# A change to a kernel

A Trainium2 kernel in raw Bass. Each change is traced through the code before it is run; then its result is given, and at the end why.

## The inputs

From the reference program:

~~~python
D_MODEL = 1024
BATCH = 1
SEQ = 256
DEPTH = 2
HEAD_DIM = 64
ROPE_DIM = HEAD_DIM // 4
ROPE_THETA = 500000.0
NORM_EPS = 1e-6
Q_BLOCK = 128
A_HEADS = D_MODEL // 128
A_WIDTH = A_HEADS * HEAD_DIM
A_PATTERNS = ((128, 1), (512, 4), (2048, 16))
B_WIDTH = D_MODEL - A_WIDTH
B_GROUP = 16
B_GROUPS = B_WIDTH // B_GROUP
B_STATE = 64
DT_MIN = 1e-3
DT_MAX = 1e-1
C_HEADS = D_MODEL // HEAD_DIM
C_NOPE = HEAD_DIM - ROPE_DIM
C_VDIM = HEAD_DIM
C_LATENT = D_MODEL // 4
IDX_HEADS = 8
IDX_DIM = 64
TOPK_MAX = 256
C_SPLITS = (C_HEADS * ROPE_DIM, C_HEADS * C_NOPE, C_LATENT, ROPE_DIM, IDX_HEADS * IDX_DIM, IDX_DIM)
C_IN = sum(C_SPLITS) + IDX_HEADS
FF_DENSE = ((8 * D_MODEL // 3 + 127) // 128) * 128
N_EXPERTS = 8
TOP_K_EXPERTS = 2
FF_EXPERT = 7 * D_MODEL // 2
kernel_name = 'hybrid_dilated_s5_dsa_moe_adaln'
~~~

The reference program's inputs, by name, type and shape:

~~~text
x: float32 [1, 256, 1024]
c: float32 [1, 1024]
w_ada: float32 [2, 1024, 6144]
b_ada: float32 [2, 6144]
g_mix: float32 [2, 1024]
g_ffn: float32 [2, 1024]
g_final: float32 [1024]
e_w_in: float32 [1, 1024, 2048]
e_w_out: float32 [1, 1024, 1024]
s5_a_re: float32 [1, 32, 64]
s5_a_im: float32 [1, 32, 64]
s5_log_dt: float32 [1, 32]
s5_b_re: float32 [1, 32, 64, 16]
s5_b_im: float32 [1, 32, 64, 16]
s5_c_re: float32 [1, 32, 16, 64]
s5_c_im: float32 [1, 32, 16, 64]
s5_d: float32 [1, 32, 16]
s5_w_glu: float32 [1, 512, 512]
s5_b_glu: float32 [1, 512]
ff_w_gate: float32 [1, 1024, 2816]
ff_w_up: float32 [1, 1024, 2816]
ff_w_down: float32 [1, 2816, 1024]
o_w_in: float32 [1, 1024, 1880]
o_w_out: float32 [1, 1024, 1024]
mla_g_kv: float32 [1, 256]
mla_w_uk: float32 [1, 256, 16, 48]
mla_w_uv: float32 [1, 256, 16, 64]
moe_w_router: float32 [1, 1024, 8]
moe_b_router: float32 [1, 8]
moe_w_gate: float32 [1, 8, 1024, 3584]
moe_w_up: float32 [1, 8, 1024, 3584]
moe_w_down: float32 [1, 8, 3584, 1024]
~~~

## The kernel

This version passes the check below. Parts that the changes do not touch are left out, as marked.

~~~python
import numpy as np
from contextlib import ExitStack
import concourse.bass as bass
from concourse import mybir
F32 = mybir.dt.float32
F32R = mybir.dt.float32r
U32 = mybir.dt.uint32
I32 = mybir.dt.int32
ALU = mybir.AluOpType
ACT = mybir.ActivationFunctionType
AX = mybir.AxisListType
P = 128
D = 1024
S = 256
NT = S // P
KD = D // P
# ... lines 17 to 34 left out
E = 8
FE = 3584
MB = FE // 512
SLOT = 4096
CHUNK, NB = 1024, 4
NCI = 4
# ... lines 41 to 54 left out
C_IOTA = 3 * P
C_CNT = C_IOTA + S
C_NEG = C_CNT + KW
# ... lines 58 to 65 left out
def constants():
# ... lines 67 to 72 left out
    for t in range(NT):
# ... lines 74 to 76 left out
        c[:, C_CNT + a:C_CNT + b] = n
# ... lines 78 to 88 left out
class Places:
    def __init__(self, nc, base, size):
        self.nc, self.base, self.size = nc, base, size
    def at(self, name, offset, shape, dt=F32):
        assert offset + int(np.prod(shape[1:])) <= self.size, name
        return self.nc.alloc_sbuf_tensor_at(name, shape, dt, offset=self.base + 4 * offset)
class Steps:
    def __init__(self, eng, sem):
        self.eng, self.sem, self.n = eng, sem, 0
        self.reg, self.per, self.at = None, 0, 0
# ... lines 99 to 107 left out
    def enter(self, reg, first, per):
        self.reg, self.per, self.at = reg, per, self.n
        self.n -= first * per
    def leave(self, first, turns):
        assert self.n + first * self.per == self.at + self.per, (self.n, self.at, self.per)
        self.n = self.at + turns * self.per
        self.reg = None
def trunk(nc, A, out):
    ctx = ExitStack()
    with ctx:
        def sb(name, shape, dt=F32):
# ... lines 119 to 126 stand in the diff
        g_col = sb("g_col", [P, 4, KD])
        bias_rows = sb("bias_rows", [P, P])
        mod_a = sb("mod_a", [P, 2, KD])
        mod_b = sb("mod_b", [P, 2, KD])
        stat = sb("stat", [P, 32])
# ... lines 132 to 138 left out
        job_tab = sb("job_tab", [P, 3 * E], I32)
        AT_UT, AT_ADA, AT_WIDE, AT_WORK = 0, KD * S, KD * S + 6 * D, KD * S + 6 * D + 2 * SLOT
        WORK = 9600
        base = (nc.sbuf_base + 31) // 32 * 32
        arena = sb("arena", [P, AT_WORK + WORK])
        at = Places(nc, base, AT_WORK + WORK).at
        uT = at("uT", AT_UT, [P, KD, S])
        ada = at("ada", AT_ADA, [P, 6 * D])
        phase_buf = at("phase_buf", AT_WIDE, [P, 2, SLOT])
        work = at("work", AT_WORK, [P, WORK])
        ring_more = at("ring_more", AT_UT, [P, NS1 - NS0, SLOT])
        w_hi = at("w_hi", AT_WIDE, [P, NB, CHUNK], F32R)
        w_lo = at("w_lo", AT_WIDE + NB * CHUNK, [P, NB, CHUNK], F32R)
        ps = [ctx.enter_context(nc.psum_tensor(f"ps{i}", [P, 512], F32)) for i in range(8)]
# ... lines 153 to 158 left out
        def cos(t, heads):
            return cst[:, C_COS + t * HALF:C_COS + (t + 1) * HALF].unsqueeze(1).broadcast_to([P, heads, HALF])
        def sin(t, heads):
            return cst[:, C_SIN + t * HALF:C_SIN + (t + 1) * HALF].unsqueeze(1).broadcast_to([P, heads, HALF])
        class Region:
            def __init__(self, buf, size, at=0):
                self.buf, self.size, self.at = buf, size, at
            def take(self, *shape):
                n = int(np.prod(shape))
                a = self.buf[:, self.at:self.at + n]
                self.at += n
                assert self.at <= self.size, self.at
                if len(shape) == 1:
                    return a
                names = "abcd"[:len(shape)]
                return a.rearrange(f"p ({' '.join(names)}) -> p {' '.join(names)}",
                                   **{x: s for x, s in zip(names, shape)})
# ... lines 176 to 178 left out
        hn = W0.take(NT, D)
        qk_tok = hn
# ... lines 181 to 190 left out
        WA = Region(ada, 6 * D)
# ... lines 192 to 231 left out
        late_in = sem("late_in")
# ... lines 233 to 236 left out
        hi_ready, lo_ready, chunk_done = sem("hi_ready"), sem("lo_ready"), sem("chunk_done")
# ... lines 238 to 242 left out
        h_ready = sem("h_ready")
        rms_ready = sem("rms_ready")
        hn_ready = sem("hn_ready")
        hnT_done = sem("hnT_done")
# ... lines 247 to 277 left out
        experts_done = sem("experts_done")
        selT_ready = sem("selT_ready")
        y_sb_ready = sem("y_sb_ready")
        scatter_done = sem("scatter_done")
        scatter_added = sem("scatter_added")
# ... lines 283 to 288 stand in the diff
        AT_X = AT_WORK + W1.at
        kcat = W1.take(NT, C_HEADS, HD)
        ckvT = W1.take(2, S)
        qiT = W1.take(4, S)
        kiT = W1.take(S)
        score = W1.take(KW)
        assert W1.at >= NT * D + 2 * KD * S
        x_hi = at("x_hi", AT_X, [P, KD, S], F32R)
        x_lo = at("x_lo", AT_X + KD * S, [P, KD, S], F32R)
# ... lines 298 to 305 left out
        WA1 = Region(ada, 6 * D)
        qT1 = WA1.take(8, S)
        kT1 = WA1.take(8, S)
        v1 = WA1.take(NT, D)
        W2 = Region(work, WORK, NT * D + 2 * KD * S)
        mid = W2.take(NT, FW)
        AT_M = AT_WORK + W2.at
        mT_hi = at("mT_hi", AT_M, [P, NT, 3, P], F32R)
        mT_lo = at("mT_lo", AT_M + NT * 3 * P, [P, NT, 3, P], F32R)
        W2.take(2 * NT * 3 * P)
        W3 = Region(work, WORK, NT * D)
        e_hi = at("e_hi", AT_WORK + W3.at, [P, KD, P], F32R)
        e_lo = at("e_lo", AT_WORK + W3.at + KD * P, [P, KD, P], F32R)
        W3.take(2 * KD * P)
        eT_hi = at("eT_hi", AT_WORK + W3.at, [P, 2, 4, P], F32R)
        eT_lo = at("eT_lo", AT_WORK + W3.at + 2 * 4 * P, [P, 2, 4, P], F32R)
        W3.take(2 * 2 * 4 * P)
# ... lines 323 to 329 stand in the diff
        cur = W3.take(NT, 2)
        lg = W3.take(NT, E)
        top = W3.take(NT, E)
        rt = W3.take(NT, 48)
        possel = W3.take(NT, E + 1)
# ... lines 335 to 340 stand in the diff
        fills = [0] * NS1
        users = {"weights": 0, "ada": 0, "split": 0}
        last = [None] * NS1
        def slot_ap(s):
            return ring[:, s, :] if s < NS0 else ring_more[:, s - NS0, :]
# ... lines 346 to 362 left out
        def ada_item(layer, sec, half):
            a = sec * D + half * 512
            got = item(w_ada[layer, :, a:a + 512], KD, 512, "ada")
            ada_items.append((got, (layer * 6 + sec) * KD + half * 4))
        def e_in_item(i):
            return item(A["e_w_in"][0, :, i * 512:(i + 1) * 512], KD, 512, "weights")
# ... lines 369 to 374 left out
        glu_w = item(A["s5_w_glu"][0], 4, 512, "weights")
        e_out = [item(A["e_w_out"][0, :, i * 512:(i + 1) * 512], KD, 512, "weights") for i in range(2)]
        def ff_pieces(kind, b, slot):
            if kind in ("gate", "up"):
                return [(block_ap(slot, KD, FW), kp(A["ff_w_" + kind][0])[:, :, bass.ds(b * FW, FW)])]
            dst = block_ap(slot, 3, D)
            rows = A["ff_w_down"][0, bass.ds(b * FW, FW), :]
# ... lines 382 to 384 left out
        ff_slot = {k: (n_item[0] + j) % NS0 for j, k in enumerate(("gate", "up", "down"))}
# ... lines 386 to 396 left out
        ff_chunk = {k: NCI * j for j, k in enumerate(FFK)}
# ... lines 398 to 421 left out
        moe_c0 = users["split"]
# ... lines 423 to 427 left out
        NI = len(moe_items)
        assert NI % NS1 == 0
        PER = NI // NS1
        CE = NCI * NI
# ... lines 432 to 488 left out
        def _(sp):
            def load(entry):
                slot, pieces, before = entry
                if before is not None:
                    sp.wait_ge(used[before[0]], before[1])
                for dst, src in pieces:
                    sp.dma_start(dst, src).then_inc(fill[slot], 16)
            def small(name, src):
                at_, n = rows_at[name]
                sp.dma_start(vec_rows[at_:at_ + n, :], src.rearrange("o (k p) -> (o k) p", p=P)).then_inc(rows_in, 16)
            flat = lambda ap: ap.rearrange("o a b -> o (a b)")
            small("c", A["c"])
            small("a_re", flat(A["s5_a_re"]))
            small("a_im", flat(A["s5_a_im"]))
            sp.dma_start(bias_rows[0:BROWS, :], A["b_ada"].rearrange("l (k p) -> (l k) p", p=P)).then_inc(bias_in, 16)
            for e in static_before:
                load(e)
            def ff_load(k, b):
                for dst, src in ff_pieces(k, b - 1 if k == "down" else b, ff_slot[k]):
                    sp.dma_start(dst, src).then_inc(fill[ff_slot[k]], 16)
            for k in FFK:
                sp.wait_ge(used[ff_last1[k][0]], ff_last1[k][1])
                ff_load(k, 1)
            with sp.Fori(0, FB - 2) as i:
                for k in FFK:
                    sp.wait_ge(lo_ready, i * CB + (ff_chunks1 + ff_chunk[k] + NCI))
# ... lines 515 to 517 left out
            def moe_load(m, e):
                kind, b = moe_items[m]
                s = m % NS1
                if kind == "down":
                    src = A["moe_w_down"][0, bass.ds(e, 1), b * 512:(b + 1) * 512, :]
                    sp.dma_start(block_ap(s, 4, D), src.rearrange("e (k p) n -> p (e k) n", p=P)).then_inc(fill[s], 16)
                else:
                    src = A["moe_w_" + kind][0, bass.ds(e, 1), :, b * 512:(b + 1) * 512]
                    sp.dma_start(block_ap(s, KD, 512), src.rearrange("e (k p) n -> p (e k) n", p=P)).then_inc(fill[s], 16)
            for m in moe_order:
                sp.wait_ge(used[moe_last0[m][0]], moe_last0[m][1])
                moe_load(m, 0)
            sp.wait_ge(router_done, 1)
            for m in range(NS0, NS1):
                moe_load(m, 0)
            def moe_wait(m, e):
                sp.wait_ge(lo_ready, e * CE + (moe_c0 + NCI * (m - NS1 + 1)))
            with sp.Fori(0, E - 1) as e:
                for m in range(NS1, NI):
                    moe_wait(m, e)
                    moe_load(m, e)
                for m in range(NS1):
                    moe_wait(NI + m, e)
                    moe_load(m, e + 1)
            for m in range(NS1, NI):
# ... lines 543 to 549 stand in the diff
                        job = sp.value_load(job_tab[0:1, bass.ds(e + E, 1)], min_val=E, max_val=2 * E)
# ... lines 551 to 556 stand in the diff
        @block.gpsimd
        def _(pool):
            step = Steps(pool, pool_steps)
            par = lambda i: s5_p[:, i, :]
            def mul(o, a, b):
# ... lines 562 to 566 left out
            def sub(o, a, b):
                step.wait()
                return step(nc.gpsimd.tensor_tensor(o, a, b, ALU.subtract))
# ... lines 570 to 572 left out
            with nc.allow_non_contiguous_dma(reason="small parameters"):
                pool.dma_start(w_r[:, :, :], A["moe_w_router"][0].rearrange("(k p) e -> p k e", p=P)).then_inc(late_in, 16)
                pool.dma_start(b_r[:, :], A["moe_b_router"].broadcast_to([P, E])).then_inc(late_in, 16)
            with nc.allow_non_contiguous_dma(reason="small parameters"):
                for i, n in enumerate(("re", "im")):
                    pool.dma_start(c_in[:, i, :, :], A["s5_c_" + n].rearrange("o (t g) c p -> (g c) (o t) p", t=4)).then_inc(s5_in, 16)
                for i, n in enumerate(("re", "im")):
                    pool.dma_start(b_in[:, i, :, :], A["s5_b_" + n].rearrange("o (j g) p c -> (g p) (o j) c", g=2)).then_inc(s5_in, 16)
# ... lines 581 to 618 left out
            for n in range(NSMALL):
                m = 1 << n
                er = powers[:, n, 0, :].unsqueeze(2).broadcast_to([P, NCH, m])
                ei = powers[:, n, 1, :].unsqueeze(2).broadcast_to([P, NCH, m])
# ... lines 623 to 644 left out
            f = lambda i: par(i).unsqueeze(2).broadcast_to([P, NCH, C_S5])
            for i, (x, y, op) in enumerate(((0, 1, ALU.subtract), (1, 0, ALU.add))):
# ... lines 647 to 651 left out
            for j in range(NCH):
# ... lines 653 to 655 left out
                z = zbuf[:, j % 2]
                o = post[:, j % 2]
                if j == 0:
                    pool.wait_ge(phase_ready, 1)
                    pool.wait_ge(qkT_done, 4)
# ... lines 661 to 668 stand in the diff
            pending = [False]
            def release(w):
                if pending[0]:
                    w.then_inc(weights_used, 1)
                    pending[0] = False
            def mm3(o, xh, xl, wh, wl, start, stop):
                mm(o, xh, wh, start=start, stop=False)
                mm(o, xh, wl, start=False, stop=False)
                return mm(o, xl, wh, start=False, stop=stop)
# ... lines 678 to 680 left out
            def s5_transposes():
                pe.wait_ge(s5_pads, 8)
                pe.wait_ge(mod_ready, 1)
                for i, bank in enumerate((5, 6, 7, 4)):
                    pad = (b_pad, c_pad)[i // 2]
                    for t in range(4):
                        w = tr(ps[bank][:, t * P:(t + 1) * P], pad[:, i % 2, t, :])
                    w.then_inc(s5_padT, 1)
            def matvec(i, bank):
                (ap, got), row = ada_items[i]
                arrived(got)
                for k in range(KD):
                    j = 32 * (k % 4)
                    w = mm(ps[bank][j:j + 32, :], c_col[:, k:k + 1].broadcast_to([P, 32]), ap[:, k, :],
# ... lines 695 to 697 left out
                for q in range(4):
                    w = mm(ps[bank][0:32, q * P:(q + 1) * P], ident[0:BROWS, row + q:row + q + 1].broadcast_to([BROWS, 32]),
                           bias_rows[0:BROWS, :], start=False, stop=q == 3, tile_position=(0, 0))
                w.then_inc(ada_done, 1)
            def columns_of(i, part, bank, c):
                pe.wait_ge(part_ready, i + 1)
                for q in range(4):
                    w = mm(ps[bank][:, c + q:c + q + 1], part[:, q * P:(q + 1) * P], sel_col, start=True, stop=True)
                return w
            def gate_of(i, part, bank):
                pe.wait_ge(part_ready, i + 1)
                mm(ps[bank][:, :], sel_col.broadcast_to([P, P]), part, start=True, stop=True).then_inc(mod_summed, 1)
            def norm(n):
                for t in range(NT):
                    pe.wait_ge(hn_ready, NT * n + t + 1)
                    for k in range(KD):
                        c = (k % 2) * S + t * P
                        w = tr(ps[k // 2][:, c:c + P], hn[:, t, k * P:(k + 1) * P])
                        if t == 0 and k == 0:
                            release(w)
                        if t == NT - 1 and k % 2:
                            w.then_inc(hnT_done, 1)
            def arrived(got):
                pe.wait_ge(fill[got[0]], got[1])
            def project(w_item, n, banks, xT, waits=(), last_sem=None):
                ap, got = w_item
                arrived(got)
                for t in range(NT):
                    if waits:
                        pe.wait_ge(*waits[t])
                    for k in range(KD):
                        w = mm(ps[banks[t]][:, 0:n], xT[:, k, t * P:(t + 1) * P], ap[:, k, 0:n],
# ... lines 730 to 752 left out
            def weigh(n, v, hh, cat0):
# ... lines 754 to 763 left out
                mm(o[r, P:2 * P], v[:, 1, hc], p_[:, 2 * P:3 * P], start=False, stop=True).then_inc(o_done, 1)
# ... lines 765 to 869 left out
            def chunk_mm(q, c, outs, xh, xl, ks, rhs, n, first, final, signal=True):
                pe.wait_ge(lo_ready, q + 1)
# ... lines 872 to 892 left out
            def ff_down(q, u0, first, final):
                pe.wait_ge(midT_ready, u0 + 2)
                for c in range(NCI):
                    i = min(c, 2)
                    n = FT[i][1]
                    pe.wait_ge(lo_ready, q + c + 1)
# ... lines 899 to 926 left out
            pe.wait_ge(h_ready, 8)
# ... lines 928 to 976 left out
            for i in range(IH):
# ... lines 978 to 980 left out
                for t in range(NT):
                    w = mm(ps[i % 2][:, KOFF[t]:KOFF[t] + KEYS[t]], qiT[r, i // 2, t * P:(t + 1) * P], kiT[r, 0:KEYS[t]],
# ... lines 983 to 985 left out
            for i, src in enumerate((q_tok, kcat)):
# ... lines 987 to 1031 left out
            pe.wait_ge(late_in, 16 * 2)
            for t in range(NT):
                for k in range(KD):
                    w = mm(ps[4][:, t * E:(t + 1) * E], uT[:, k, t * P:(t + 1) * P], w_r[:, k, :],
# ... lines 1036 to 1040 left out
            mm(ps[5][:, 0:E], tri, member(0), start=True, stop=True)
            mm(ps[5][:, E:2 * E], tri, member(1), start=True, stop=False)
            mm(ps[5][:, E:2 * E], ones, member(0), start=False, stop=True)
            mm(ps[5][:, 2 * E:3 * E], ones, member(0), start=True, stop=False)
            mm(ps[5][:, 2 * E:3 * E], ones, member(1), start=False, stop=True).then_inc(pos_done, 1)
            def gather(g):
# ... lines 1047 to 1059 stand in the diff
            UF = FB * NT
            def expert(job, g, gather_next):
                def unit(b):
                    return job * MB + (UF + b)
                def chunks(kind, b):
                    return job * CE + (moe_c0 + NCI * moe_at[kind, b])
                def project(kind, b, bank):
                    for c in range(NCI):
                        chunk_mm(chunks(kind, b) + c, c, [ps[bank][:, :]], eh, el, (2 * c, 2 * c + 1), halves(512), 512,
# ... lines 1069 to 1074 left out
                def down(b, cs=range(NCI)):
                    pe.wait_ge(midT_ready, unit(b) + 1)
                    for c in cs:
                        pe.wait_ge(lo_ready, chunks("down", b) + (c + 1))
                        for half in range(2):
                            n = slice(half * 512, (half + 1) * 512)
# ... lines 1081 to 1104 left out
                down(MB - 2, (0, 1))
                transposes(MB - 1)
                down(MB - 2, (2, 3))
                down(MB - 1)
            def scatter(t, banks):
# ... lines 1110 to 1115 stand in the diff
            pe.wait_ge(tables_ready, 1)
            n_over = pe.value_load(job_tab[0:1, 2 * E:2 * E + 1], min_val=0, max_val=E)
            with pe.If(n_over > 0):
                with pe.Fori(0, E) as e:
                    n_e = pe.value_load(job_tab[0:1, bass.ds(e, 1)], min_val=0, max_val=S)
                    with pe.If(n_e > OVER):
                        job = pe.value_load(job_tab[0:1, bass.ds(e + E, 1)], min_val=E, max_val=2 * E)
# ... lines 1123 to 1125 left out
            pe.wait_ge(selT_ready, n_over + (E + 1))
            pe.wait_ge(y_sb_ready, n_over * 2 + (E * 2 + 2))
# ... lines 1128 to 1130 left out
        def _(act):
# ... lines 1132 to 1137 left out
            act.dma_start(ident, A["consts"][:, C_ID:C_ID + P]).then_inc(ident_in, 16)
            small("g_mix", A["g_mix"].rearrange("l (o d) -> o (l d)", o=1))
            small("g_ffn", A["g_ffn"].rearrange("l (o d) -> o (l d)", o=1))
            small("g_kv", A["mla_g_kv"])
            small("d", A["s5_d"].rearrange("o g c -> o (g c)"))
            small("b_glu", A["s5_b_glu"])
            act.dma_start(log_dt, A["s5_log_dt"].broadcast_to([P, G_S5])).then_inc(dt_in, 16)
            act.dma_start(h[:, :, :], x_tok).then_inc(x_in, 16)
            act.dma_start(cst[:, P:], A["consts"][:, P:]).then_inc(consts_in, 16)
# ... lines 1147 to 1149 left out
            fn(s5_p[:, LR:LI + 1, :], turned("a_re", 2 * NCH).rearrange("p (a j) -> p a j", a=2), ACT.Copy)
            fn(g_col[:, :, :], turned("g_mix", 4 * KD).rearrange("p (a k) -> p a k", a=4), ACT.Copy)
            fn(g_kv[:, :], turned("g_kv"), ACT.Copy)
            fn(s5_d[:, :], turned("d"), ACT.Copy)
            fn(s5_bg[:, :], turned("b_glu"), ACT.Copy, scale=0.5).then_inc(cols_ready, 1)
            act.wait_ge(dt_in, 16)
            for g in range(2):
                rows_g = slice(g * P_S5, (g + 1) * P_S5)
# ... lines 1158 to 1164 left out
            def pads():
                act.wait_ge(s5_in, 16 * 4)
                act.wait_ge(consts_in, 16)
                for i in range(2):
                    for g in range(2):
                        fn(c_pad[:, i, :, g * P_S5:(g + 1) * P_S5], c_in[:, i, :, :], ACT.Copy,
                           scale=cst[:, C_HM + g:C_HM + g + 1]).then_inc(s5_pads, 1)
                for i in range(2):
                    act.wait_ge(bbar_ready, i + 1)
                    for g in range(2):
                        rows_g = slice(g * P_S5, (g + 1) * P_S5)
                        fn(b_pad[rows_g, i, :, :].rearrange("p t (j x) -> p (t j) x", x=2 * C_S5)[:, :, g * C_S5:(g + 1) * C_S5],
                           b_bar[rows_g, i, :, :], ACT.Copy).then_inc(s5_pads, 1)
            def s5_weights():
                for i, (dst, scale) in enumerate(((s5_bT[:, 0], 1.0), (s5_bT[:, 1], 1.0), (s5_cT[:, 0], 1.0),
                                                  (s5_cT[:, 1], -1.0), (s5_cT[:, 2], -1.0))):
                    bank = ps[(5, 6, 7, 7, 4)[i]]
                    act.wait_ge(s5_padT, (1, 2, 3, 3, 4)[i])
                    fn(dst, bank[:, :].rearrange("p (t q) -> p t q", t=4), ACT.Copy, scale=scale).then_inc(s5_wT_ready, 1)
            def part_out(i, part, bank, summed=0):
# ... lines 1185 to 1187 left out
                fn(part, ps[bank][:, :], ACT.Copy).then_inc(part_ready, 1)
            def gate_out(row, half, bank, summed):
                act.wait_ge(mod_summed, summed)
                fn(gate_row[:, row, half * 512:(half + 1) * 512], ps[bank][:, :], ACT.Copy).then_inc(gate_ready, 1)
            def rms(src, junk, width, n):
# ... lines 1193 to 1196 left out
                fn(stat[:, 2:4], stat[:, 0:2], ACT.Sqrt, bias=eps[:, 0:1], scale=1.0 / width).then_inc(rms_ready, 1)
            def norm_stats(n):
                if n == 0:
                    act.wait_ge(x_in, 16)
                elif n < 4:
                    act.wait_ge(h_ready, 4 * n)
# ... lines 1203 to 1206 left out
            def norm_out(n):
                m = n % 2
                act.wait_ge(mod_ready, n + 1)
                for k in (0, 1, 4, 5):
                    act.wait_ge(hnT_done, 4 * n + k // 2 + 1)
                    fn(uT[:, k, :], ps[k // 2][:, (k % 2) * S:(k % 2 + 1) * S], ACT.Identity, scale=mod_a[:, m, k:k + 1],
                       bias=mod_b[:, m, k:k + 1]).then_inc(uT_ready, 1)
            def norm_hi(n):
                for k in range(KD):
                    act.wait_ge(uT_ready, KD * n + k + 1)
                    fn(x_hi[:, k, :], uT[:, k, :], ACT.Copy).then_inc(x_hi_ready, 1)
            def high(q, c, src, n=P):
# ... lines 1219 to 1221 left out
                fn(w, src, ACT.Copy).then_inc(hi_ready, 1)
# ... lines 1223 to 1241 left out
            def head_out(n, dst, pair):
                act.wait_ge(o_done, n + 1)
                fn(dst[:, pair, :], ps[4 + pair % 2][:, 0:S], ACT.Copy).then_inc(cat_ready, 1)
            def probsT_out(n):
# ... lines 1246 to 1248 left out
                fn(pT[:, n % 2, :], ps[2 + n % 2][:, 0:KW], ACT.Copy).then_inc(pT_ready, 1)
# ... lines 1250 to 1254 left out
            for i in range(4):
                act.wait_ge(proj_done, i + 1)
                t, a = i % 2, (i // 2) * 512
                fn(heads(qk_tok[:, t, a:a + 512], 8)[:, :, ROPE:], heads(ps[i][:, :], 8)[:, :, ROPE:],
                   ACT.Copy).then_inc(nope_done, 1)
            s5_weights()
            for t in range(NT):
                act.wait_ge(proj_done, 5 + t)
                fn(v_tok[:, t, :], ps[4 + t][:, :], ACT.Copy).then_inc(vs_ready, 1)
            for i in range(2):
                act.wait_ge(proj_done, 7 + i)
                fn(s_inT[:, 2 * i:2 * i + 2, :], ps[6 + i][:, :].rearrange("p (c s) -> p c s", c=2), ACT.Copy).then_inc(vs_ready, 1)
            for i, dst in ((1, qT), (3, kT)):
                act.wait_ge(qkT_done, i + 1)
                fn(dst[:, 2:4, :], ps[i][:, :].rearrange("p (c s) -> p c s", c=2), ACT.Copy).then_inc(qkT_ready, 1)
# ... lines 1270 to 1300 left out
            def midT_high(u0):
                for t in range(NT):
# ... lines 1303 to 1305 left out
                    fn(mT_hi[0:n, t, 2, :], ps[2 + t][0:n, 2 * P:3 * P], ACT.Copy).then_inc(midT_hi_ready, 1)
            norm_stats(1)
            act.wait_ge(h_ready, 4)
# ... lines 1309 to 1330 left out
            def evac(j):
                if j in (1, 2):
                    act.wait_ge(chunk_done, proj_end(j))
                    for t in range(NT):
                        fn(q_tok[:, t, 8 * j - 8:8 * j, ROPE:], heads(ps[2 * j + t][:, 0:384], 8), ACT.Copy).then_inc(nope_done, 1)
                if j == 3:
                    act.wait_ge(chunk_done, proj_end(j))
                    for t in range(NT):
                        fn(ckr[:, t, :], ps[6 + t][:, 0:LAT + ROPE], ACT.Copy).then_inc(nope_done, 1)
                if j == 4:
                    act.wait_ge(chunk_done, proj_end(j))
                    for t in range(NT):
                        fn(q_i[:, t, :, ROPE:], heads(ps[t][:, :], 8)[:, :, ROPE:], ACT.Copy).then_inc(nope_done, 1)
# ... lines 1344 to 1358 left out
            for i in range(4):
                t, half = i // 2, i % 2
                act.wait_ge(kv_done, i + 1)
                fn(kcat[:, t, 8 * half:8 * half + 8, ROPE:], heads(ps[4 + i][:, 0:384], 8), ACT.Copy).then_inc(kn_ready, 1)
            for i in range(2):
                act.wait_ge(idxT_done, i + 1)
                fn(qiT[:, 2 * i:2 * i + 2, :], ps[4 + i][:, :].rearrange("p (c s) -> p c s", c=2), ACT.Copy).then_inc(idxT_ready, 1)
# ... lines 1366 to 1370 left out
            for i in range(8):
                act.wait_ge(qkT_done, 5 + i)
                dst = (qT1, kT1)[i // 4]
                fn(dst[:, 2 * (i % 4):2 * (i % 4) + 2, :], ps[4 + i % 4][:, :].rearrange("p (c s) -> p c s", c=2),
                   ACT.Copy).then_inc(qkT_ready, 1)
# ... lines 1376 to 1384 left out
                if hh % 2 == 0:
                    part_out(16 + i, parts2[:, i % 2, :], 6, (0, 0, 8, 9, 10, 11, 12, 13)[i])
                probsT_out(n)
                if hh % 2 and i in (0, 1, 6, 7):
                    gate_out(i // 4, i % 2, 7, (8, 9, 0, 0, 0, 0, 14, 15)[i])
# ... lines 1390 to 1395 stand in the diff
            def slots_in(g):
                for i in range(2):
                    act.wait_ge(gather_done, g * 2 + (i + 1))
                    for k in range(4 * i, 4 * i + 4):
                        w = fn(x_e[:, k, :], ps[6 + i][:, (k % 4) * P:(k % 4 + 1) * P], ACT.Identity, scale=mod_a[:, 1, k:k + 1],
                               bias=mod_b[:, 1, k:k + 1])
                    w.then_inc(x_e_ready, 1)
            def slots_high(g):
                for i in range(2):
                    act.wait_ge(x_e_ready, g * 2 + (i + 1))
                    fn(e_hi[:, 4 * i:4 * i + 4, :], x_e[:, 4 * i:4 * i + 4, :], ACT.Copy).then_inc(e_hi_ready, 1)
            def expert(job, g, gather_next):
                def convert(kind, b, cs=range(NCI)):
                    m = moe_at[kind, b]
                    item_high(job * CE + (moe_c0 + NCI * m), m % NS1,
                              job * (16 * PER) + (moe_fill0[m % NS1] + 16 * (m // NS1 + 1)), moe_chunk, cs)
                def silu_of(b):
                    act.wait_ge(chunk_done, job * CE + (moe_c0 + NCI * (moe_at["gate", b] + 1)))
                    act.wait_ge(midT_done, job * MB + (UF + b))
                    fn(mid_e[:, :], ps[0][:, :], ACT.Silu).then_inc(silu_done, 1)
                def midT_high_of(b):
                    act.wait_ge(midT_done, job * MB + (UF + b + 1))
                    fn(eT_hi[:, b % 2, :, :], ps[2][:, :].rearrange("p (i t) -> p i t", i=4), ACT.Copy).then_inc(midT_hi_ready, 1)
# ... lines 1419 to 1434 left out
                if gather_next:
                    act.wait_ge(chunk_done, job * CE + (moe_c0 + NCI * (moe_at["up", MB - 1] + 1)))
# ... lines 1437 to 1443 left out
            with act.If(act.value_load(job_tab[0:1, 2 * E:2 * E + 1], min_val=0, max_val=E) > 0):
                with act.Fori(0, E) as e:
                    n_e = act.value_load(job_tab[0:1, bass.ds(e, 1)], min_val=0, max_val=S)
                    with act.If(n_e > OVER):
                        job = act.value_load(job_tab[0:1, bass.ds(e + E, 1)], min_val=E, max_val=2 * E)
# ... lines 1449 to 1453 left out
        def _(dve):
# ... lines 1455 to 1461 left out
            def columns(i, layer, summed, bank):
# ... lines 1463 to 1467 left out
            def low(q, c, src, n=P):
                dve.wait_ge(hi_ready, q + 1)
                f = src.free_size()
                V.tensor_tensor(w_lo[0:n, c, 0:f], src, w_hi[0:n, c, 0:f].bitcast(F32), ALU.subtract).then_inc(lo_ready, 1)
# ... lines 1472 to 1474 left out
            def norm_scale(n, count):
                dve.wait_ge(rms_ready, count)
                chained(V.reciprocal(stat[:, 4:6], stat[:, 2:4]))
                for t in range(NT):
                    V.tensor_scalar(hn[:, t, :], h[:, t, :], stat[:, 4 + t:5 + t], None, ALU.mult).then_inc(hn_ready, 1)
            def norm_out(n):
                m = n % 2
                for k in (2, 3, 6, 7):
                    dve.wait_ge(hnT_done, 4 * n + k // 2 + 1)
                    V.tensor_scalar(uT[:, k, :], ps[k // 2][:, (k % 2) * S:(k % 2 + 1) * S], mod_a[:, m, k:k + 1], mod_b[:, m, k:k + 1],
                                    ALU.mult, ALU.add).then_inc(uT_ready, 1)
            def norm_split(n):
                m = n % 2
                for k in range(KD):
                    dve.wait_ge(hnT_done, 4 * n + k // 2 + 1)
                    V.tensor_scalar(uT[:, k, :], ps[k // 2][:, (k % 2) * S:(k % 2 + 1) * S], mod_a[:, m, k:k + 1],
                                    mod_b[:, m, k:k + 1], ALU.mult, ALU.add).then_inc(uT_ready, 1)
                for k in range(KD):
                    dve.wait_ge(x_hi_ready, KD * (n - 1) + k + 1)
                    V.tensor_tensor(x_lo[:, k, :], uT[:, k, :], x_hi[:, k, :].bitcast(F32), ALU.subtract).then_inc(x_ready, 1)
# ... lines 1495 to 1529 left out
            def residual(gates, m, base, in0=None):
                dve.wait_ge(gate_ready, gates)
                for i in range(4):
# ... lines 1533 to 1541 left out
                    V.tensor_tensor(x, x, tmp, ALU.add).then_inc(h_ready, 1)
# ... lines 1543 to 1632 left out
            def midT_low(u0):
                for t in range(NT):
# ... lines 1635 to 1638 left out
                    V.tensor_tensor(mT_lo[0:n, t, 2, :], ps[2 + t][0:n, 2 * P:3 * P], mT_hi[0:n, t, 2, :].bitcast(F32),
                                    ALU.subtract).then_inc(midT_ready, 1)
# ... lines 1641 to 1682 left out
            chained(V.reciprocal(stat[:, 4:6], stat[:, 2:4]))
            for t in range(NT):
                V.tensor_scalar(ckr[:, t, 0:LAT], ckr[:, t, 0:LAT], stat[:, 4 + t:5 + t], None, ALU.mult).then_inc(ckv_ready, 1)
            for t in range(NT):
                dve.wait_ge(chunk_done, proj_end(5))
                kk = k_iw[:, t, :]
                step(V.tensor_copy(kk[:, ROPE:HD], ps[2 + t][:, ROPE:HD]))
                step(V.tensor_scalar(kk[:, 2 * HD:], ps[2 + t][:, HD:HD + IH], IH ** -0.5, None, ALU.mult))
                rope(kk[:, 0:HD].unsqueeze(1), ps[2 + t][:, 0:HD].unsqueeze(1), t, 1, rope_done)
                dve.wait_ge(rope_done, 9 + t)
                step.wait()
                step(V.tensor_copy(kk[:, HD:2 * HD], kk[:, 0:HD]))
# ... lines 1695 to 1697 left out
            for t in range(NT):
                kr = kr_t[:, :].unsqueeze(1)
                rope(kr, ckr[:, t, LAT:].unsqueeze(1), t, 1, dve_steps)
                step.n += 1
                step.wait()
                V.tensor_copy(kcat[:, t, :, 0:ROPE], kr.broadcast_to([P, C_HEADS, ROPE])).then_inc(rope_done, 1)
# ... lines 1704 to 1710 left out
            for i in range(IH):
                dve.wait_ge(relu_ready, i + 1)
                for t in range(NT):
                    c = slice(KOFF[t], KOFF[t] + KEYS[t])
# ... lines 1715 to 1732 left out
            chained(V.tensor_scalar(selneg, selneg, BIG, None, ALU.subtract))
# ... lines 1734 to 1740 left out
                if hh == 12:
                    columns(1, 1, 13, 7)
            residual(6, 0, 4)
            norm_scale(3, 5)
# ... lines 1745 to 1750 stand in the diff
            step(V.memset(possel[:, :, E:E + 1], -1.0))
            step(V.memset(comb[:, :, E:E + 1], 0.0))
            step.wait()
            for t in range(NT):
# ... lines 1755 to 1760 left out
            V.tensor_tensor(rt[:, :, 41:42], top[:, :, 1:2], top[:, :, 0:1], ALU.subtract).then_inc(gap_ready, 1)
# ... lines 1762 to 1783 left out
            step(V.tensor_copy(job_tab[:, 0:E], cnt))
            step(V.tensor_copy(job_tab[:, 2 * E:2 * E + 1], rnd[:, E - 1:E]))
            step.wait()
            chained(V.tensor_tensor(rnd, rnd, over, ALU.subtract))
            chained(V.tensor_scalar(rnd, rnd, float(E), None, ALU.add))
            V.tensor_copy(job_tab[:, E:2 * E], rnd).then_inc(tables_ready, 1)
            for t in range(NT):
                step(V.tensor_copy(info[:, t, 0:1], cst[:, C_TOK + t:C_TOK + t + 1]))
            UF = FB * NT
            def select(e, g, rnd_):
                step.wait()
                for t in range(NT):
                    step(V.tensor_scalar(cur[:, t, 0:1], possel[:, t, bass.ds(e, 1)], float(-P * rnd_), None, ALU.add))
                    step(V.tensor_copy(info[:, t, 1:2], comb[:, t, bass.ds(e, 1)]))
                step.wait()
                for t in range(NT):
                    w = V.tensor_scalar(sel[:, t, :], iota(P), cur[:, t, 0:1], None, ALU.is_equal)
# ... lines 1801 to 1803 left out
            def slots_low(g):
                for i in range(2):
                    dve.wait_ge(e_hi_ready, g * 2 + (i + 1))
                    k = slice(4 * i, 4 * i + 4)
                    V.tensor_tensor(e_lo[:, k, :], x_e[:, k, :], e_hi[:, k, :].bitcast(F32), ALU.subtract).then_inc(e_ready, 1)
# ... lines 1809 to 1813 left out
            def expert(job, e_next, g, gather_next):
                def convert(kind, b, cs=range(NCI)):
                    m = moe_at[kind, b]
                    item_low(job * CE + (moe_c0 + NCI * m), m % NS1, moe_chunk, cs)
                def mids_of(b):
                    dve.wait_ge(chunk_done, job * CE + (moe_c0 + NCI * (moe_at["up", b] + 1)))
                    dve.wait_ge(silu_done, job * MB + (UF + b + 1))
                    V.tensor_tensor(mid_e[:, :], mid_e[:, :], ps[1][:, :], ALU.mult).then_inc(mid_ready, 1)
                def midT_low_of(b):
                    dve.wait_ge(midT_hi_ready, job * MB + (UF + b + 1))
                    V.tensor_tensor(eT_lo[:, b % 2, :, :], ps[2][:, :].rearrange("p (i t) -> p i t", i=4),
                                    eT_hi[:, b % 2, :, :].bitcast(F32), ALU.subtract).then_inc(midT_ready, 1)
# ... lines 1826 to 1864 left out
            def y_out(job, half):
                dve.wait_ge(chunk_done, job * CE + moe_c0)
                dve.wait_ge(scatter_done, job * 4)
                n = slice(half * 512, (half + 1) * 512)
                V.tensor_tensor(y_sb[:, n], ps[4 + half][:, :], gate_row[:, 1, n], ALU.mult).then_inc(y_sb_ready, 1)
            def scattered(job, t, half, bank):
                dve.wait_ge(scatter_done, job * 4 + (2 * t + half + 1))
                y = h[:, t, half * 512:(half + 1) * 512]
                V.tensor_tensor(y, y, ps[bank][:, :], ALU.add).then_inc(scatter_added, 1)
# ... lines 1874 to 1882 left out
            n_over = dve.value_load(job_tab[0:1, 2 * E:2 * E + 1], min_val=0, max_val=E)
            with dve.If(n_over > 0):
                with dve.Fori(0, E) as e:
                    n_e = dve.value_load(job_tab[0:1, bass.ds(e, 1)], min_val=0, max_val=S)
                    with dve.If(n_e > OVER):
                        job = dve.value_load(job_tab[0:1, bass.ds(e + E, 1)], min_val=E, max_val=2 * E)
# ... lines 1889 to 1893 left out
            n_jobs = n_over + E
# ... lines 1895 to 1897 left out
                scattered(n_jobs, 0, half, 6 + half)
            for half in range(2):
                scattered(n_jobs, 1, half, 4 + half)
            dve.wait_ge(scatter_added, n_jobs * 4 + 4)
            V.memset(eps[:, :], EPS).then_inc(experts_done, 1)
# ... lines 1903 to 1911 stand in the diff
        "ff_w_gate", "ff_w_up", "ff_w_down", "o_w_in", "o_w_out", "mla_g_kv", "mla_w_uk", "mla_w_uv",
        "moe_w_router", "moe_b_router", "moe_w_gate", "moe_w_up", "moe_w_down"]
def kernel(**inputs):
    import concourse.bacc as bacc
    from concourse.bass_utils import run_bass_kernel_spmd as run
# ... lines 1917 to 1925 left out
    out = nc.dram_tensor("out_0", (1, S, D), F32, kind="ExternalOutput").ap()
# ... lines 1927 to 1929 left out
~~~

## The check

Each version is built for the chip and then run in the instruction-level simulator with its race detector on. The run must end, and the outputs must be finite and agree with the reference within bounds. A version can fail by a data race, a semaphore race, a deadlock, NaN or inf, wrong values, a read of memory that it has not written, or a refusal by the build. The simulator fills memory that was never written with NaN and refuses most reads of bytes that still belong to an earlier tile.

## Change 1, to the kernel above

~~~diff
--- before.py
+++ after.py
@@ -119,8 +119,11 @@
             return ctx.enter_context(nc.sbuf_tensor(name, shape, dt))
         def sem(name):
             return ctx.enter_context(nc.semaphore(name))
+        place = lambda: (nc.sbuf_base + 31) // 32 * 32
+        cst_base = place()
         cst = sb("cst", [P, NC])
         h = sb("h", [P, NT, D])
+        gate_base = place()
         gate_row = sb("gate_row", [P, 2, D])
         ring = sb("ring", [P, NS0, SLOT])
         c_col = sb("c_col", [P, KD])
@@ -283,6 +286,9 @@
         eps_ready = sem("eps_ready")
         final_steps = sem("final_steps")
         stat_ready = sem("stat_ready")
+        hn_hi_ready = sem("hn_hi_ready")
+        hn_split = sem("hn_split")
+        g_last_in = sem("g_last_in")
         W1 = Region(work, WORK - 256)
         q_tok = W1.take(NT, C_HEADS, HD)
         ctxT = q_tok.rearrange("p t h d -> p (t h d)").rearrange("p (k s) -> p k s", k=KD)
@@ -323,7 +329,8 @@
         x_e = W3.take(KD, P)
         y_sb = W3.take(D)
         mid_e = W3.take(512)
-        sel = W3.take(NT, P)
+        sel = at("sel", AT_WORK + W3.at, [P, NT, P], F32R)
+        W3.take(NT * P)
         selT = W3.take(S)
         info = W3.take(NT, 2)
         slot_info = W3.take(2)
@@ -335,6 +342,10 @@
         comb = W3.take(NT, E + 1)
         jobs = W3.take(3 * E)
         final_y = hn
+        hn_hi = [nc.alloc_sbuf_tensor_at(f"hn_hi{t}", [P, D], F32R, offset=a)[:, :]
+                 for t, a in enumerate((gate_base, cst_base + 4 * C_CNT))]
+        hn_lo = at("hn_lo", AT_WORK, [P, NT, D], F32R)
+        g_last = ring[:, 0, 0:D]
         w_ada = A["w_ada"]
         kp = lambda ap: ap.rearrange("(k p) n -> p k n", p=P)
         stream = []
@@ -543,7 +554,8 @@
                 moe_wait(m, E - 1)
                 moe_load(m, E - 1)
             sp.wait_ge(tables_ready, 1)
-            with sp.If(sp.value_load(job_tab[0:1, 2 * E:2 * E + 1], min_val=0, max_val=E) > 0):
+            n_over = sp.value_load(job_tab[0:1, 2 * E:2 * E + 1], min_val=0, max_val=E)
+            with sp.If(n_over > 0):
                 with sp.Fori(0, E) as e:
                     n_e = sp.value_load(job_tab[0:1, bass.ds(e, 1)], min_val=0, max_val=S)
                     with sp.If(n_e > OVER):
@@ -551,6 +563,8 @@
                         for m in range(NI):
                             moe_wait(m, job)
                             moe_load(m, e)
+            sp.wait_ge(lo_ready, n_over * CE + (moe_c0 + CE * E))
+            sp.dma_start(g_last, A["g_final"].unsqueeze(0).broadcast_to([P, D])).then_inc(g_last_in, 16)
             sp.wait_ge(y_final, 2)
             sp.dma_start(out_tok, final_y).then_inc(out_stored, 16)
             sp.wait_ge(out_stored, 16)
@@ -661,8 +675,6 @@
                 for i in range(2):
                     w = nc.gpsimd.tensor_tensor(o[:, i], z, phase[:, i, j, :].unsqueeze(1).broadcast_to([P, 2, S]), ALU.mult)
                 w.then_inc(post_ready, 1)
-            pool.wait_ge(h_ready, 12)
-            pool.dma_start(gate_row[:, 0, :], A["g_final"].unsqueeze(0).broadcast_to([P, D])).then_inc(late_in, 16)
         @block.tensor
         def _(pe):
             mm = nc.tensor.matmul
@@ -1047,13 +1059,14 @@
                 pe.wait_ge(sel_ready, g + 1)
                 for bank in range(2):
                     for k in range(4):
-                        kk = 4 * bank + k
+                        o = ps[6 + bank][:, k * P:(k + 1) * P]
+                        d = slice((4 * bank + k) * P, (4 * bank + k + 1) * P)
                         for t in range(NT):
-                            w = mm(ps[6 + bank][:, k * P:(k + 1) * P], hn[:, t, kk * P:(kk + 1) * P], sel[:, t, :],
-                                   start=t == 0, stop=t == NT - 1)
+                            mm(o, hn_hi[t][:, d], sel[:, t, :], start=t == 0, stop=False)
+                            w = mm(o, hn_lo[:, t, d], sel[:, t, :], start=False, stop=t == NT - 1)
                     w.then_inc(gather_done, 1)
                 for t in range(NT):
-                    w = mm(ps[3][:, 0:2], sel[:, t, :], info[:, t, :], start=t == 0, stop=t == NT - 1)
+                    w = mm(ps[3][:, 0:2], sel[:, t, :].bitcast(F32), info[:, t, :], start=t == 0, stop=t == NT - 1)
                 w.then_inc(info_done, 1)
             eh = lambda k, t: e_hi[:, k, :]
             el = lambda k, t: e_lo[:, k, :]
@@ -1110,6 +1123,7 @@
                 for half in range(2):
                     mm(ps[banks[half]][:, :], selT[:, t * P:(t + 1) * P], y_sb[:, half * 512:(half + 1) * 512],
                        start=True, stop=True).then_inc(scatter_done, 1)
+            pe.wait_ge(hn_split, NT)
             gather(0)
             with pe.Fori(0, E) as e:
                 expert(e, e, True)
@@ -1390,6 +1404,10 @@
             head_out(A_HEADS + C_HEADS - 1, ctxT, C_HEADS // 2 - 1)
             norm_stats(3)
             norm_out(3)
+            act.wait_ge(h_ready, 12)
+            for t in range(NT):
+                act.wait_ge(hn_ready, 3 * NT + t + 1)
+                fn(hn_hi[t], hn[:, t, :], ACT.Copy).then_inc(hn_hi_ready, 1)
             act.wait_ge(gap_ready, 1)
             fn(rt[:, :, 40:41], rt[:, :, 41:42], ACT.Exp).then_inc(gap_exp, 1)
             UF = FB * NT
@@ -1745,6 +1763,10 @@
             dve.wait_ge(late_in, 16 * 2)
             dve.wait_ge(mod_ready, 4)
             norm_out(3)
+            dve.wait_ge(hnT_done, 16)
+            for t in range(NT):
+                dve.wait_ge(hn_hi_ready, t + 1)
+                V.tensor_tensor(hn_lo[:, t, :], hn[:, t, :], hn_hi[t].bitcast(F32), ALU.subtract).then_inc(hn_split, 1)
             dve.wait_ge(router_done, 1)
             for t in range(NT):
                 step(V.tensor_tensor(lg[:, t, :], ps[4][:, t * E:(t + 1) * E], b_r[:, :], ALU.add))
@@ -1903,9 +1925,9 @@
             dve.wait_ge(rms_ready, 6)
             V.reciprocal(stat[:, 4:6], stat[:, 2:4]).then_inc(stat_ready, 1)
             dve.wait_ge(stat_ready, 1)
-            dve.wait_ge(late_in, 16 * 3)
+            dve.wait_ge(g_last_in, 16)
             for t in range(NT):
-                V.scalar_tensor_tensor(final_y[:, t, :], h[:, t, :], stat[:, 4 + t:5 + t], gate_row[:, 0, :],
+                V.scalar_tensor_tensor(final_y[:, t, :], h[:, t, :], stat[:, 4 + t:5 + t], g_last,
                                        ALU.mult, ALU.mult).then_inc(y_final, 1)
 _INS = ["x", "c", "w_ada", "b_ada", "g_mix", "g_ffn", "g_final", "e_w_in", "e_w_out", "s5_a_re", "s5_a_im",
         "s5_log_dt", "s5_b_re", "s5_b_im", "s5_c_re", "s5_c_im", "s5_d", "s5_w_glu", "s5_b_glu",
~~~

### Trace

1. The hunks in order.
- Setup: `place`, `cst_base` and `gate_base` record where `cst` and `gate_row` start.
- Semaphores: `hn_hi_ready`, `hn_split`, `g_last_in`.
- `sel` becomes an F32R tensor at `W3.at`, and `W3.take(NT * P)` still moves the cursor by 256.
- `hn_hi[0]` covers the start of `gate_row`; `hn_hi[1]` starts at column `C_CNT` of `cst`; `hn_lo` is at `AT_WORK`; `g_last` is `ring[:, 0, 0:D]`.
- SP: `n_over` is hoisted; a wait on `lo_ready` and a DMA into `g_last` are added.
- Pool: the `h_ready` wait and the DMA into `gate_row[:, 0, :]` go away.
- PE: `gather` uses two F32R matmuls per `t`; the info matmul bitcasts `sel`; `hn_split` is awaited before `gather(0)`.
- ACT: two copies into `hn_hi`. DVE: two subtractions into `hn_lo`; the final multiply waits on `g_last_in` and reads `g_last`.

2. `hn_hi[0]`: 1024 floats, exactly `gate_row[:, 0, :]`. Who still needs that row? `gate_out(i // 4, ...)` fills row 0 for i = 0, 1 and row 1 for i = 6, 7. The reader of row 0 in layer 1 is `residual(6, 0, 4)`, which makes four `h_ready` increments. `norm_stats(n)` waits on `4 * n`, so the third residual ends at 12. ACT runs `act.wait_ge(h_ready, 12)` before its copy, and the gate reads precede those additions on DVE, a strict FIFO. Afterwards `y_out` reads `gate_row[:, 1, n]` only, and the final multiply has moved to `g_last`. The row is free.

3. Address form: `gate_base` is taken just before `sb("gate_row", ...)` with the rounding that `arena` uses for `base`, so the alias falls on the tensor. 4 * C_CNT = 4 * 640 = 2560 bytes is a multiple of 4, as the element size requires.

4. `hn_hi[1]`: C_CNT = 384 + 256 = 640, so columns 640 to 1663. KW is 384 if the three P blocks read from `p_` and `pT` are its width, and then C_NEG = 1024 and the alias runs to C_NEG + 640. Which live constants could lie there? The identity and `iota` lie below 640. One later read is certain: `cst[:, C_TOK + t:C_TOK + t + 1]` into `info`, after the ACT copy. The offsets in lines 58 to 65, with `C_TOK` and `NC`, are left out. If `C_TOK` were under 1664, token numbers would be lost; if `NC` were under 1664, `h` would be hit. The printed lines show neither, so this remains a risk and not a finding.

5. Earlier readers of that part of `cst`: the count and mask tables serve the attention work, whose result feeds the residual that raises `h_ready` to 12. ACT waits for that value. No printed line reads C_CNT or C_NEG afterwards.

6. ACT copies: `hn_ready` grows by 2 per norm; before norm 3 it is 6, so `3 * NT + t + 1` is 7, then 8. `norm_scale(3, 5)` gives those. By then ACT has passed `norm_out(3)`, so no stale count can meet the wait. Source and target are SBUF, an F32R copy as for `x_hi`.

7. `hn_lo` takes the bytes of `hn`, if `W0` begins at the start of `work` (that line is left out; the in-place intent fits `final_y = hn`). Who reads `hn` before it is overwritten? PE transposes: `hnT_done` rises at t = 1, k = 1, 3, 5, 7, four per norm, so 16 is reached at the last transpose, and matmuls complete in program order. ACT's copy of tile t is behind `hn_hi_ready >= t + 1`. The subtraction is elementwise at one address with two inputs, so no 2-port mode reorders it. Old `gather` was the other reader and now uses the pair. If `W0` began elsewhere, `hn_lo` would need another owner check; nothing printed suggests that.

8. Can these waits lock? DVE does its `norm_out(3)` first, ACT does its own before the copies; both raise `uT_ready`, so PE can finish the router regardless. ACT then copies with no dependence on the split, DVE subtracts, then waits `router_done`. ACT's `gap_ready` comes later from DVE. PE waits `hn_split >= 2` only before `gather(0)`. The chain is acyclic.

9. Gather, bank 0, k = 0: t = 0 hi `start=True`, t = 0 lo, t = 1 hi, t = 1 lo `stop=True`; d = 0:128. Bank 1, k = 3: d = 896:1024, output columns 384:512 of `ps[7]`. Each column group closes before the next `start` clears the bank's bits, so the clear harms no open sum; the Trainium skill on PSUM makes `first_mm` clear bits, not data. Both operands are F32R with K = 128, M = 128 and N = 128. `sel` holds 0 and 1, so hi plus lo restores `hn` to well below any sensible bound.

10. `sel` has other users? DVE writes it in `select` by `is_equal`, under the F32R name, and the info matmul sees `.bitcast(F32)` beside F32 `info`. Could a transpose read it with an F32 identity? No printed line does; `scatter` reads `selT`, whose writing lines are left out, and `slot_info` with a token number suggests an `iota` comparison. The last reader in `gather` is still the info matmul, which raises `info_done`, so the order against the next `select` keeps its shape.

11. `g_last`: is ring slot 0 idle? Job j covers chunks from `j * CE + moe_c0`; jobs 0 to E + n_over − 1 end at `moe_c0 + CE * E + n_over * CE`, the exact wait. With n_over = 0 that is the end of expert 7; with n_over = 1, the end of job 8. `low` waits `hi_ready` and reads the source itself, so the last `lo_ready` means both ACT and DVE have left every slot. All `moe_load` DMAs were consumed by then through their `fill` counts. SP's `n_over` is read after `tables_ready`, and a loaded value in a wait after the `If` is the form that PE has in `pe.wait_ge(selT_ready, n_over + (E + 1))`.

12. Removed Pool DMA: `late_in` now totals 32, and the remaining waits on it ask for 32 in PE and DVE; the 48 wait is gone. `g_last_in` has one DMA and one wait of 16. SP issues it before `y_final`, and it depends only on splits that DVE did earlier, so there is no cycle.

13. `final_y` overwrites `hn_lo` at the end: DVE has passed `scatter_done` for `n_jobs`, whose matmuls follow every gather on PE. Safe. SBUF does not grow; three semaphores are added.

14. Weighing. Every printed ordering holds, and the new counts agree with their increments. The riskiest access is the ACT write of `hn_hi[1]` over `cst`: its timing is closed by `act.wait_ge(h_ready, 12)`, its extent against `C_TOK` and `NC` rests on lines not printed. A fault there would give a refused read in this check, and wrong values on a chip. The forecast is a pass.

Verdict before the run: it passes the check (chance of passing: 72 in 100).

### Result

The version passed the check.

## Why change 1 passed

A near version deadlocked:

~~~text
DeadlockException: Deadlock detected!
simulate(): machine quiescent with 37 timeline(s) still parked — deadlock:
  core 0 I-2960: parked on SemWait { wait: SyncWait { sync_type: semaphore, id: 156, ant_name: Some("member_ready"), wait_mode: sem_ge_imm, wait_value: Some(1), wait_reg: None }, receive_overhead_ns: 29 }
  core 0 I-5566: parked on SemWait { wait: SyncWait { sync_type: semaphore, id: 132, ant_name: Some("h_ready"), wait_mode: sem_ge_imm, wait_value: Some(16), wait_reg: None }, receive_overhead_ns: 4 }
[cut]
~~~

From that version to this one:

~~~diff
--- before.py
+++ after.py
@@ -1405,5 +1405,5 @@
             norm_stats(3)
             norm_out(3)
-            act.wait_ge(h_ready, 16)
+            act.wait_ge(h_ready, 12)
             for t in range(NT):
                 act.wait_ge(hn_ready, 3 * NT + t + 1)
~~~

The riskiest place is ACT's write of `hn_hi[0]`, which lies on `gate_row[:, 0, :]`, and of `hn_hi[1]`, which starts inside `cst`. Both must come after the third residual, yet the count awaited must be one that residuals reach before ACT copies.

`norm_stats(n)` waits on `4 * n`, and `residual` adds four. `residual(6, 0, 4)`, just before `norm_scale(3, 5)`, therefore brings `h_ready` to 12. The MoE additions raise `scatter_added` instead. `act.wait_ge(h_ready, 12)` is met, and `norm_stats(3)` has already required 12, so the added wait delays nothing.

With 16, the message shows I-5566 parked on `h_ready` for 16, matching the altered line. No `hn_hi_ready` follows, so DVE would stop at `dve.wait_ge(hn_hi_ready, t + 1)` before `dve.wait_ge(router_done, 1)` and the routing. I-2960, parked on `member_ready` for 1, is likely PE waiting for that routing; the message names no engine and is cut.

The rule comes from the code and the message: a wait must not exceed what its increments can deliver.

On a chip. No chip run of this version is shown, and a pass in the simulator leaves that open.

The trace in hindsight. Step 2 decides it: four increments per residual make 12 after the third, so the wait is met once row 0 has been read. Step 8 closes the cycle question: ACT's copies do not depend on DVE's split.

Step 4 left open `C_TOK` and `NC`, whose definitions are left out. The pass makes harmful overlap unlikely for this run but does not print the offsets. Step 7 assumed where `W0` begins, and step 10 rested on unseen writers of `selT` and on an unseen wait for `info_done`; the pass supports both without showing the lines.

To carry over. When an added wait guards memory that is being reused, count the semaphore's increments up to that point: enough to cover the last reader, and no more than are issued without work that the waiting engine does only after the wait.
